# A change to a kernel

A Trainium2 kernel in raw Bass. Each change is traced through the code before it is run; then its result is given, and at the end why.

## The inputs

From the reference program:

~~~python
D_MODEL = 1024
BATCH = 1
SEQ = 256
DEPTH = 1
D_MIX = D_MODEL
HEAD_DIM = 64
NSA_HEADS = 8
NSA_KV_HEADS = 2
NSA_WIDTH = NSA_HEADS * HEAD_DIM
KV_W = NSA_KV_HEADS * HEAD_DIM
CONV_GROUPS = 8
CONV_WIDTH = D_MIX - NSA_WIDTH
CONV_K = 3
CMP_BLK = 32
CMP_STRIDE = 16
SEL_BLK = 64
SEL_TOPN = 8
WINDOW = 512
Q_BLK = 64
FORCE_SCORE = 1e4
REL_BUCKETS = 32
REL_MAX_DIST = 128
PEER_HEADS = 8
PEER_NKEYS = 128
PEER_EXPERTS = PEER_NKEYS * PEER_NKEYS
PEER_QDIM = 128
PEER_TOPK = 16
PEER_CHUNK = 128
EPS = 1e-6
IN_SIZES = (NSA_WIDTH, KV_W, KV_W, KV_W, KV_W, KV_W, KV_W, NSA_HEADS * 3,
            CONV_WIDTH, CONV_WIDTH, CONV_WIDTH)
IN_COLS = sum(IN_SIZES)
SPLIT_POINTS = tuple(int(v) for v in np.cumsum(IN_SIZES)[:-1])
ATT_HEADS = 8
ATT_HEAD_DIM = 128
ATT_WIDTH = ATT_HEADS * ATT_HEAD_DIM
MOBA_BLOCK = 256
MOBA_TOPK = 3
Q_CHUNK = 128
ROPE_THETA = 500000.0
ROPE_DIM = ATT_HEAD_DIM // 4
GDN_HEADS = 8
GDN_KDIM = 128
GDN_VDIM = 128
GDN_KWIDTH = GDN_HEADS * GDN_KDIM
def setup_inputs(seed=0):
    out = dict(first_inputs(seed))
    for name, value in second_inputs(seed + 1).items():
        if name != "x":
            out[name + "_2"] = value
    return out
def setup_inputs(seed=0):
    import zlib
    import numpy as np
    out = dict(_drawn_inputs(seed))
    spreads = {}
    factors = {'ln_ffn_g': 2.837, 'cmp_pe_k': 8.0, 'norm_attn_g': 3.153, 'norm_conv_g': 3.226}
    for name, (base, spread) in spreads.items():
        noise = np.random.default_rng([zlib.crc32(name.encode()), seed]).standard_normal(out[name].shape)
        drawn = base * np.exp(spread * noise) if base else spread * noise
        out[name] = __import__('jax').numpy.asarray(drawn.astype(out[name].dtype))
    for name, factor in factors.items():
        out[name] = (out[name] * factor).astype(out[name].dtype)
    return out
~~~

## The kernel

This version passes the check below. Parts that the changes do not touch are left out, as marked.

~~~python
import itertools
import math
from contextlib import ExitStack
import numpy as np
import concourse.bass as bass
from concourse import mybir
F32 = mybir.dt.float32
U32 = mybir.dt.uint32
ALU = mybir.AluOpType
ACT = mybir.ActivationFunctionType
AX = mybir.AxisListType.X
MUL, ADD, SUB, MAX, MIN = ALU.mult, ALU.add, ALU.subtract, ALU.max, ALU.min
P, D, S = 128, 1024, 256
# ... lines 14 to 18 left out
K_ID, K_ONE, K_UT, K_LV, K_NEG = 0, 128, 256, 384, 384 + 7 * 128
# ... lines 20 to 26 left out
V_C, V_BMOD, V_LNM, V_LNF, V_NA, V_NC, V_CW = 0, 8, 56, 64, 72, 76, 80
# ... lines 28 to 58 left out
        for after, f, args, kw, tok, inc in self.items:
# ... lines 60 to 70 left out
        self.t, self.free = t, []
# ... lines 72 to 74 left out
    def take(self):
        for _ in self.banks:
            b = self.banks[self.n % len(self.banks)]
            self.n += 1
            if b.free is not None:
                b.old, b.free = b.free, None
                return b
        raise AssertionError("no bank is free")
def build(nc, x, cst, oh, pc, cmpw, keysT, rel, rows, ab, w_mod, w_in, w_out, wq, puv,
          w_in2, wba, wbb, wo2, out, scr):
    ctx = ExitStack()
    with ctx:
# ... lines 87 to 92 left out
        PE, V, A, G, SP = (Queue(sem(n)) for n in ("s_pe", "s_dve", "s_act", "s_pool", "s_sp"))
        ps = Banks([Bank(ctx.enter_context(nc.psum_tensor(f"ps{i}", [P, 512], F32))) for i in range(8)])
        mm, tr = nc.tensor.matmul, nc.tensor.transpose
        act, cpv = nc.scalar.activation, nc.vector.tensor_copy
        tt_, ts_, stt = nc.vector.tensor_tensor, nc.vector.tensor_scalar, nc.vector.scalar_tensor_tensor
        ttr, red, rec = nc.vector.tensor_tensor_reduce, nc.vector.tensor_reduce, nc.vector.reciprocal
        K = sb("K", [P, K_END])
        PV = sb("PV", [P, V_END])
        X = sb("X", [P, 2, D])
        hT = sb("hT", [P, 8, S])
        tok2 = sb("tok2", [P, 2, D])
        acc = sb("acc", [P, 2, D])
        rowb = sb("rowb", [P, 4, D])
        abb = sb("abb", [P, 16])
        W = sb("W", [P, NSLOT, 8, 512])
        AR = sb("AR", [P, NGB * D])
        st = sb("st", [P, 64])
        modc = sb("modc", [P, 40])
        ident = K[:, K_ID:K_ID + P]
        ones = K[:, K_ONE:K_ONE + P]
        UT = K[:, K_UT:K_UT + P]
        eps = K[:, K_EPS:K_EPS + 1]
        at = [0]
        def ar(n):
            a = AR[:, at[0]:at[0] + n]
            at[0] += n
            assert at[0] <= NGB * D, at[0]
            return a
        plan = []
        for n in (0, 1, 2, 3):
# ... lines 123 to 131 stand in the diff
        for a in (4096, 5120, 4608, 5632, 6144, 6656):
            plan.append((w_in2, a, 512))
        plan += [(w_in2, 3072, 512), (w_in2, 3584, 512)]
        plan += [(w_in2, 8208, 512), (wba, 0, 512), (w_in2, 8720, 512), (wba, 512, 512)]
        plan += [(w_in2, 7168, 512), (w_in2, 7680, 512)]
        plan += [(w_in2, 9232, 512), (wbb, 0, 512), (w_in2, 9744, 512), (wbb, 512, 512)]
        plan += [(wo2, 0, 512), (wo2, 512, 512)]
        wsem = [dsem(f"s_w{i}") for i in range(NSLOT)]
        landed = {}
        def load_w(i, after=()):
            if i < len(plan):
                src, a, n = plan[i]
                for k in (0, 4):
                    landed[i] = SP.dma(nc.sync.dma_start, wsem[i % NSLOT], W[:, i % NSLOT, k:k + 4, 0:n],
                                       src[:, 8 * a + k * n:8 * a + (k + 4) * n].rearrange("p (k n) -> p k n", k=4), after=after)
        turn = [0]
        def next_w():
            i = turn[0]
            turn[0] += 1
            return i, W[:, i % NSLOT], landed[i]
        def done_w(i, tok):
            load_w(i + NSLOT, [tok])
        s_in = dsem("s_in")
        s_in2 = dsem("s_in2")
        s_in3 = dsem("s_in3")
        s_row = dsem("s_row")
        s_rows = [dsem(f"s_row{r}") for r in range(4)]
        mixT = sb("mixT", [P, 8, S])
        t_pc = A.dma(nc.scalar.dma_start, s_in, PV[:, :], pc)
# ... lines 161 to 192 left out
        R_LNF, R_POST, R_G1, R_G2 = (rowb[:, r, :] for r in range(4))
        RT = sb("RT", [P, 6 * 256])
        t_neg = V(nc.vector.memset, PT[32:33, 1, 0:8], NEG)
        b = ps.take()
        t = PE(mm, b.t[0:8, 0:383], tab, oh_sb, start=True, stop=True, after=b.old + [t_oh, t_neg])
# ... lines 198 to 200 left out
        b.free = [t]
# ... lines 202 to 204 left out
        def flip_bias():
            for q in range(4):
                b = ps.take()
                t = PE(mm, b.t[:, :], K[:, K_FLIP:K_FLIP + P], mixT[:, 2 * q:2 * q + 2, :].rearrange("p h j -> p (h j)"),
# ... lines 209 to 212 left out
        cs = st[:, 0:8]
        t_cs = A(act, cs, PV[:, V_C:V_C + 8], ACT.Silu, after=[t_pc])
        def mod_halves(b):
            parts = []
            def columns(n, buf, e, t):
                for j in range(4):
                    lhsT, one, t1 = ((buf[0:1, j * 128:j * 128 + 128], ones[0:1, 0:1], e) if j < 2 else
                                     (buf[:, j * 128:j * 128 + 128], ones[:, 0:1], t))
                    t2 = PE(mm, b.t[:, 4 * n + j:4 * n + j + 1], lhsT, one, start=True, stop=True, after=b.old + [t1, t_in])
                return t2
            for n in range(4):
                buf = hT[:, 2 * n:2 * n + 2, :].rearrange("p k t -> p (k t)")
                i, w, t_w = next_w()
                r = ps.take()
                for k in range(8):
                    tp = PE(mm, r.t[0:1, 0:256], cs[:, k:k + 1], w[:, k, 0:256], start=(k == 0), stop=(k == 7),
                            after=r.old + [t_w, t_cs])
                t = V(ts_, buf[:, 256:512], w[:, 0, 256:512], cs[:, 0:1], None, MUL, after=[t_w, t_cs])
                for k in range(1, 8):
                    t = V(stt, buf[:, 256:512], w[:, k, 256:512], cs[:, k:k + 1], buf[:, 256:512], MUL, ADD, after=[t])
                e = A(act, buf[0:1, 0:256], r.t[0:1, 0:256], ACT.Copy, after=[tp])
# ... lines 234 to 239 left out
        def mod_sum(buf, free):
            i, w, t_w = next_w()
            gtt = nc.gpsimd.tensor_tensor
            t = G(gtt, w[:, :, :], w[:, :, :], cs.unsqueeze(2).to_broadcast([P, 8, 512]), MUL, after=[t_w, t_cs])
            t = G(gtt, w[:, 0:4, :], w[:, 0:4, :], w[:, 4:8, :], ADD, after=[t])
            t = G(gtt, w[:, 0:2, :], w[:, 0:2, :], w[:, 2:4, :], ADD, after=[t])
            t = G(gtt, buf, w[:, 0, :], w[:, 1, :], ADD, after=[t] + free)
            done_w(i, t)
            return t
        def mod_cols_sum(b, c, buf, t):
            for j in range(4):
                t2 = PE(mm, b.t[:, c + j:c + j + 1], buf[:, j * 128:j * 128 + 128], ones[:, 0:1], start=True, stop=True,
                        after=b.old + [t, t_in])
            return t2
        def mod_row_mm(buf, t):
            b = ps.take()
            return b, PE(mm, b.t[:, :], ones, buf, start=True, stop=True, after=b.old + [t, t_in])
        def mod_row_add(r, n, b, t):
            o = rowb[:, r, n * 512:n * 512 + 512]
            b.free = [V(tt_, o, b.t[:, :], o, ADD, after=[t, t_rows[r]])]
            return b.free[0]
        def mod_row(r, n):
            i, w, t_w = next_w()
            b = ps.take()
            for k in range(8):
                t = PE(mm, b.t[:, :], cs[:, k:k + 1].to_broadcast([P, P]), w[:, k, :],
                       start=(k == 0), stop=(k == 7), after=b.old + [t_w, t_cs])
            done_w(i, t)
# ... lines 268 to 287 stand in the diff
            b.free = [t1]
            t2 = V(stt, sc, sc, 1.0, PV[:, g:g + 8], ADD, MUL, after=[t1])
            return sh, sc, t2
        def rms(src, n, dst, after):
            t = V(ttr, junk[:, 0:n], src, src, 1.0 / n, EPS, MUL, ADD, dst, after=after)
            t = A(act, dst, dst, ACT.Sqrt, after=[t])
            return V(rec, dst, dst, after=[t])
        def norm_x(a, rst, after_x, buf, after_buf):
            t = rms(X[:, a, :], D, rst, after_x)
            return V(ts_, buf[:, a, :], X[:, a, :], rst, None, MUL, after=[t] + after_buf)
        def tok_at(a, k):
            return tok2[:, a, k * P:k * P + P]
        def norm_T(tiles, buf, t_buf, sc, sh, after_s, both=True):
            done = []
            lo, n = tiles[0] * P, len(tiles) * P
            for k2 in range(4):
                b = ps.take()
                for kk in range(2):
                    for m, a in enumerate(tiles):
                        k = 2 * k2 + kk
                        t = PE(tr, b.t[:, kk * 256 + m * 128:kk * 256 + m * 128 + 128],
                               buf(a, k), ident, after=b.old + [t_buf[m], t_in])
                for kk in range(2):
                    k = 2 * k2 + kk
                    src, dst = b.t[:, kk * 256:kk * 256 + n], hT[:, k, lo:lo + n]
                    if both and k2 % 2 == 0:
                        if sh is None:
# ... lines 315 to 317 left out
                    elif sh is None:
                        e = A(act, dst, src, ACT.Copy, scale=sc[:, k:k + 1], after=[t] + after_s)
                    else:
                        e = A(act, dst, src, ACT.Identity, scale=sc[:, k:k + 1], bias=sh[:, k:k + 1], after=[t] + after_s)
                    done.append(e)
                b.free = [e]
            return done, t
        t_xb = [norm_x(a, st[:, 8 + a:9 + a], [t_x], tok2, []) for a in range(2)]
        b = ps.take()
        t = mod_halves(b)
        skew = bass.AP(tensor=scr.tensor, offset=0, ap=[[1, P], [384, 8], [1, 256]])
        t_sk = SP.dma(nc.sync.dma_start, s_sk, mixT[:, :, :], skew, after=[t_scr])
        for g in range(2):
            for c in (0, 2144):
                t_cw = SP.dma(nc.sync.dma_start, s_cw, cw[g * 64:g * 64 + 64, c:c + 2144], cmpw[:, c:c + 2144])
        sh1, sc1, t_m1 = mod_affine(b, t, 0, V_LNM, 0)
        t_h, t_xn = norm_T((0, 1), tok_at, t_xb, sc1, sh1, [t_m1])
        def of_k(t_r, k):
            return t_r[k:k + 1] if len(t_r) == 8 else t_r
        def feat(w, cols, rhs, t_w, t_r, b, o, m=P):
            for k in range(8):
                t = PE(mm, b.t[0:m, o:o + S], cols(w, k), rhs[:, k, :], start=(k == 0), stop=(k == 7),
                       after=b.old + [t_w] + of_k(t_r, k))
            return t
        def col(c, n=P):
            return lambda w, k: w[:, k, c:c + n]
        def token(w, c, n, rhs, a, t_w, t_r, b, o):
            for k in range(8):
                t = PE(mm, b.t[:, o:o + n], rhs[:, k, a * 128:a * 128 + 128], w[:, k, c:c + n],
# ... lines 347 to 353 stand in the diff
        i, w, t_w = next_w()
        t_q = []
        for j2 in range(2):
            b = ps.take()
            for jj in range(2):
                t = feat(w, col((2 * j2 + jj) * 128), hT, t_w, t_h, b, jj * 256)
            e = A(act, qT[:, 2 * j2:2 * j2 + 2, :], b.t[:, :].rearrange("p (j t) -> p j t", j=2), ACT.Copy, scale=0.125,
                  after=[t])
            b.free = [e]
            t_q.append(e)
        done_w(i, t)
        mod_next()
        i, w, t_w = next_w()
        t_blk = [[], []]
        for v in range(2):
            b = ps.take()
            t = feat(w, col(v * 128), hT, t_w, t_h, b, 0)
            src = b.t[:, 0:256].rearrange("p (n q) -> p q n", q=16)
            for u in range(2):
                pe = cw[:, v * 32 + u * 16:v * 32 + u * 16 + 16].unsqueeze(2).to_broadcast([P, 16, 15])
                t_blk[v].append(V(tt_, blk[:, v, u * 16:u * 16 + 16, :], src[:, :, u:u + 15], pe, ADD, after=[t, t_cw]))
            b.free = t_blk[v][-1:]
        b = ps.take()
        t = feat(w, col(256), hT, t_w, t_h, b, 0)
        t_ks = A(act, ksT, b.t[:, 0:256], ACT.Copy, after=[t])
        b.free = [t_ks]
        b = ps.take()
        for a in range(2):
            t = token(w, 384, 128, hT, a, t_w, t_h, b, 256 + a * 128)
        t_vs = A(act, vtok[:, :, 0, :], b.t[:, 256:512].rearrange("p (a d) -> p a d", a=2), ACT.Copy, after=[t])
        b.free = [t_vs]
        done_w(i, t)
        mod_next()
        t_B = flip_bias()
        i, w, t_w = next_w()
        b = ps.take()
        t = feat(w, col(0), hT, t_w, t_h, b, 0)
        t_kw = A(act, kwT, b.t[:, 0:256], ACT.Copy, after=[t])
        b.free = [t_kw]
        b = ps.take()
        for a in range(2):
            t = token(w, 128, 152, hT, a, t_w, t_h, b, a * 256)
        done_w(i, t)
        mod_next()
        src = b.t[:, :].rearrange("p (a d) -> p a d", a=2)
        t_vw = A(act, vtok[:, :, 1, :], src[:, :, 0:128], ACT.Copy, after=[t])
        t_gt = A(act, gts, src[:, :, 128:152], ACT.Sigmoid, after=[t])
        b.free = [t_gt]
        t_rows = {}
        def load_row(r, after):
            t_rows[r] = SP.dma(nc.sync.dma_start, s_rows[r], rowb[:, r, :], rows[r, :].partition_broadcast(P), after=after)
        load_row(2, [])
# ... lines 406 to 416 left out
        def compress(v):
            b = ps.take()
            for q in range(32):
                for g in range(2):
                    r = slice(g * 64, g * 64 + 64)
                    t = PE(mm, b.t[r, 0:15], cw[r, 64 + v * 2048 + q * 64:64 + v * 2048 + q * 64 + 64], blk[r, v, q, :],
# ... lines 423 to 426 left out
        def compress_k():
            b = ps.take()
            for g in range(2):
                r = slice(g * 64, g * 64 + 64)
                t = PE(mm, b.t[r, 0:15], cw[r, 64 + 4096:64 + 4160], zcmp[r, 0, 0:15], start=True, stop=True,
# ... lines 432 to 434 left out
        def compress_v():
            bs = [ps.take(), ps.take()]
            for g in range(2):
                r = slice(g * 64, g * 64 + 64)
                t = PE(mm, bs[g].t[0:15, 0:64], zcmp[r, 1, 0:15], cw[r, 64 + 4160:64 + 4224], start=True, stop=True,
# ... lines 440 to 446 left out
        Pb0, Pb1 = [tok2[:, n, :] for n in range(2)], [R_POST, R_LNF]
# ... lines 448 to 455 left out
        def cmp_s1(a):
            n = 7 if a == 0 else 15
            bs = [ps.take(), ps.take()]
            for h in range(8):
                g, j = h // 4, h % 4
                t = PE(mm, bs[g].t[:, j * 16:j * 16 + n], qT[g * 64:g * 64 + 64, j, a * 128:a * 128 + 128],
                       kcT[g * 64:g * 64 + 64, 0:n], start=True, stop=True, after=bs[g].old + t_q + [t_c["k"]])
            t_c["s", a] = bs, t
        def cmp_s2(a):
# ... lines 465 to 475 left out
            t = V(tt_, pcv, pcv, mx.unsqueeze(2).to_broadcast([P, 8, n]), SUB, after=[t])
            t_c["e", a] = A(act, pcv, pcv, ACT.Exp, after=[t])
        def cmp_s3(a):
# ... lines 479 to 486 left out
            t_c["p", a] = V(tt_, pcv, pcv, sm.unsqueeze(2).to_broadcast([P, 8, n]), MUL, after=[t])
        def add_o(a, g, lhsT, rhs, after, last):
            t = PE(mm, O[a].t[g * 64:g * 64 + 64, :], lhsT, rhs, start=not o_open[a][g], stop=last,
# ... lines 490 to 492 left out
        def cmp_turn(a, g):
            n = 7 if a == 0 else 15
            b = ps.take()
            for j in range(4):
                t = PE(tr, b.t[0:n, j * 128:j * 128 + 128], Pc[:, a, 4 * g + j, 0:n], ident, after=b.old + [t_c["p", a]])
            e = A(act, pcT[0:n, g, :], b.t[0:n, :], ACT.Copy, after=[t] + t_c.get(("o", g), []))
# ... lines 499 to 508 left out
        def scores_mm(u):
# ... lines 510 to 514 left out
            for j0 in range(0, 4, per):
                b = ps.take()
                for j in range(j0, j0 + per):
                    t = PE(mm, b.t[:, (j - j0) * nk:(j - j0) * nk + nk], qT[g * 64:g * 64 + 64, j, a * 128:a * 128 + 128],
# ... lines 519 to 536 left out
        def weigh(u):
# ... lines 538 to 542 left out
            stage[u, "e"] = V(tt_, pu_, pu_, sm2[:, u, 4:8].unsqueeze(2).to_broadcast([P, 4, nk]), MUL, after=[t])
        def turn_p(u):
# ... lines 545 to 549 left out
            for kt in range(a + 1):
                b = ps.take()
                for j in range(4):
                    t = PE(tr, b.t[:, j * 128:j * 128 + 128], pu_[:, j, kt * 128:kt * 128 + 128], ident,
                           after=b.old + [stage[u, "e"]])
                e = A(act, PT[:, u % 2, kt * 512:kt * 512 + 512], b.t[:, :], ACT.Copy, after=[t] + old)
# ... lines 556 to 568 left out
        def conv_step(j, a):
            c0, c = a * P, slice(a * P, a * P + P)
            wc = [PV[:, V_CW + r * 4 + j:V_CW + r * 4 + j + 1] for r in range(3)]
# ... lines 572 to 581 left out
        for n, dst in enumerate((cbT, ccT, None)):
            i, w, t_w = next_w()
            for j2 in range(2):
                b = ps.take()
                for jj in range(2):
                    t = feat(w, col((2 * j2 + jj) * 128), hT, t_w, t_h, b, jj * 256)
                src = b.t[:, :].rearrange("p (j t) -> p j t", j=2)
                if dst is not None:
                    e = A(act, dst[:, 2 * j2:2 * j2 + 2, :], src, ACT.Copy, after=[t])
# ... lines 591 to 595 left out
                if j2 == 1:
                    done_w(i, t)
                    mod_next()
# ... lines 599 to 605 left out
        def norm_root(key, n, src, after):
            b = ps.take()
            for j in range(4):
                t = PE(mm, b.t[:, 0:P], ones, src[:, j, :], start=(j == 0), stop=(j == 3), after=b.old + after)
# ... lines 610 to 612 left out
        def conv_mix(a):
            c = slice(a * P, a * P + P)
            n = nrm[:, a, :]
            e = V(rec, n, n, after=[t_cn["c", a]])
            for j in range(4):
                t_mk[a][4 + j] = V(stt, mixT[:, 4 + j, c], oc[:, j, c], PV[:, V_NC + j:V_NC + j + 1], n, MUL, MUL,
                                   after=[e, t_oc[a][j], t_B])
                t_mix[a].append(t_mk[a][4 + j])
        osqs = (osq0, osq0)
        rats = (nrm[:, 2, :], junk[:, 512:640])
        t_os = {}
        def attn_root(a):
            t = A(act, osqs[a], O[a].t[:, :].rearrange("p (j t) -> p j t", j=4), ACT.Square,
                  after=[stage[3 + 4 * a, "O"], stage[1 + 4 * a, "O"]] + t_c["o", 0] + t_c["o", 1] + t_jx[-1:]
                  + ([t_n[0]] if a else []))
            t_os[a] = t
            norm_root(("a", a), rats[a], osqs[a], [t])
        def attn_mix(a, free=[]):
            e = V(rec, rats[a], rats[a], after=[t_cn["a", a]])
            for j in range(4):
                t = V(stt, mixT[:, j, a * P:a * P + P], O[a].t[:, j * P:j * P + P], PV[:, V_NA + j:V_NA + j + 1],
                      rats[a], MUL, MUL, after=[e, t_os[a], t_B] + free)
                t_mk[a][j] = t
                t_mix[a].append(t)
            O[a].free = [t]
        t_mix, t_mk = [[], []], [{}, {}]
        t_mc, t_g1 = [], []
# ... lines 640 to 647 stand in the diff
        qp = mixT
        t_jx = []
        o_banks = {}
        def attn_mm(a, n, k0=0, k1=8):
            i, w, t_w = w_o[n]
            if k0 == 0:
                o_banks[a, n] = ps.take(), None
            b = o_banks[a, n][0]
            for k in range(k0, k1):
                t = PE(mm, b.t[:, :], mixT[:, k, a * P:a * P + P], w[:, k, :], start=(k == 0), stop=(k == 7),
                       after=b.old + [t_w, t_mk[a][k]])
            if k1 == 8 and a == 1:
                done_w(i, t)
            o_banks[a, n] = b, t
            t_mixfree[a] = t
        def attn_add(a, n):
            b, t = o_banks[a, n]
            o = junk[:, n * 512:n * 512 + 512]
            xs = X[:, a, n * 512:n * 512 + 512]
            e = V(tt_, o, b.t[:, :], R_G1[:, n * 512:n * 512 + 512], MUL, after=[t] + t_g1 + t_jx[-1:] + [t_cn["a", a]])
            b.free = [e]
            t_x1[a].append(V(tt_, xs, xs, o, ADD, after=[e]))
            t_jx.append(t_x1[a][-1])
        t_hx = {}
        q_bank = {}
        t_keyfree = []
# ... lines 674 to 682 left out
        def q_norm2(a, free):
# ... lines 684 to 687 left out
            t_hx[a], t_hx[a, "x"] = norm_T((a,), xnb[a], [t], sc2, sh2, [t_m2] + free, both=(a == 0))
        def q_project(a, m, js=(0, 1)):
            c = slice(a * 128, a * 128 + 128)
            i, w, t_w = w_q[m // 2]
# ... lines 692 to 694 left out
            for j in js:
                q = 2 * (m % 2) + j
                for k in range(8):
                    t = PE(mm, b.t[:, j * 128:j * 128 + 128], w[:, k, q * 128:q * 128 + 128], hT[:, k, c],
                           start=(k == 0), stop=(k == 7), after=b.old + [t_w, t_hx[a][k]])
            if js[-1] == 0:
                return
            e = A(act, qp[:, 2 * m:2 * m + 2, c], b.t[:, 0:256].rearrange("p (j t) -> p j t", j=2), ACT.Copy,
# ... lines 703 to 705 left out
            if a == 1 and m % 2:
                done_w(i, t)
        H2 = ([tok2[:, g, :] for g in range(2)],
              [mixT[:, 4 * g:4 * g + 4, :].rearrange("p k t -> p (k t)") for g in range(2)])
        def q_back(a, g, k4, free):
            c = a * 128 + g * 64
            b = ps.take()
            for kk in range(4):
                for q in range(2):
                    t = PE(mm, b.t[q * 64:q * 64 + 64, kk * 128:kk * 128 + 128], hT[:, 4 * k4 + kk, c:c + 64], ident,
                           start=True, stop=True, after=b.old + t_hx[a])
            e = A(act, H2[a][g][:, k4 * 512:k4 * 512 + 512], b.t[:, :], ACT.Copy, after=[t] + free)
            b.free = [e]
            t_h2[a].append(e)
        def key_scores(a, m):
            bs = [ps.take(), ps.take()]
            for p_ in range(2):
                for q in range(2):
                    h = 2 * m + q
                    t = PE(mm, bs[p_].t[:, q * 128:q * 128 + 128],
# ... lines 726 to 730 left out
        v16, ifl, iu = (RT[:, n * 256:n * 256 + 256].rearrange("p (h c s) -> p h c s", h=8, c=2) for n in range(3))
        iu = iu.bitcast(U32)
        cab, i12 = (RT[:, n * 256:n * 256 + 256].rearrange("p (c s) -> p c s", c=2) for n in (3, 4))
        t16, ci = RT[:, 1280:1408], RT[:, 1408:1536].bitcast(U32)
        sw = R_G2.rearrange("p (q k) -> p q k", q=4)
# ... lines 736 to 745 left out
        t_idx, t_gw = {}, {}
        t_eq = {}
        def spread(src, nh, after):
            b = ps.take()
            for q in range(2):
                for g in range(2):
                    t = PE(mm, b.t[q * 64:q * 64 + 64, g * 8 * nh:g * 8 * nh + 8 * nh], ident[:, g * 64:g * 64 + 64],
                           src.rearrange("p (m q) -> p q m", q=2)[:, q, :], start=True, stop=True, after=b.old + after)
            return b, t
        def route(a, hold):
# ... lines 756 to 758 left out
            def pieces(h0, nh, t_f, t_e):
# ... lines 760 to 767 left out
                for h in range(h0, h0 + nh):
                    t_idx[a, h] = t_new
                t = V(red, hr, g3, AX, ADD, after=[t_e])
                t = V(rec, hr, hr, after=[t])
                t = V(tt_, g3, g3, hr.unsqueeze(2).to_broadcast([P, nh, 16]), MUL, after=[t])
# ... lines 773 to 777 left out
                for h in range(h0, h0 + nh):
                    t_gw[a, h] = t
# ... lines 780 to 788 left out
            for h0, nh in groups:
# ... lines 790 to 823 left out
                for u in range(nh):
                    h = h0 + u
                    c0.append(V(tt_, cand[u].rearrange("p (i j) -> p i j", i=16),
                                v16[:, h, 0, :].unsqueeze(2).to_broadcast([P, 16, 16]),
                                v16[:, h, 1, :].unsqueeze(1).to_broadcast([P, 16, 16]), ADD, after=t_sel))
# ... lines 829 to 841 left out
                t_x = V(tt_, g3, t163[:, hs, :], t163[:, hs, 0:1].to_broadcast([P, nh, 16]), SUB, after=c3)
# ... lines 843 to 865 left out
                for c in range(2):
                    src = cab[:, c, cs_].rearrange("p (h s) -> p h s", h=nh)
                    t = V(tt_, eq, src.unsqueeze(3).to_broadcast([P, nh, 16, 16]),
                          i16.unsqueeze(1).unsqueeze(1).to_broadcast([P, nh, 16, 16]), ALU.is_equal, after=[t] + t_eq.get("hold", []))
                    yield
                    t = V(tt_, eq, eq, ifl[:, hs, c, :].unsqueeze(2).to_broadcast([P, nh, 16, 16]), MUL, after=[t])
# ... lines 872 to 882 left out
            for _ in range(3):
                for _ in range(5):
                    yield
                flush(1)
        def advance(gen, n):
            for _ in range(n):
                for _ in gen:
                    break
        qp = mixT
        conv_step(2, 0)
        conv_step(3, 0)
        turn_p(3)
        pv_(2)
        pv_(3)
        attn_root(0)
        norm_root(("c", 0), nrm[:, 0, :], cbT[:, :, 0:P], t_oc[0])
        rb = [mod_row_mm(*t_ms[4 + n]) for n in range(2)]
        attn_mix(0)
        conv_mix(0)
        for n in range(2):
            t_g1.append(mod_row_add(2, n, *rb[n]))
        attn_mm(0, 0)
        for j in range(4):
            conv_step(j, 1)
        attn_add(0, 0)
        attn_mm(0, 1)
# ... lines 909 to 925 stand in the diff
                q_back(0, g, k4, [t_hx[0, "x"]] if g == 0 else [stage[3, "T"]])
        q_project(0, 1)
        while (0, 0) not in t_idx or (0, 0) not in t_gw:
            advance(routes[0], 1)
        ring = [[n, [t_gel[0], t_gel[1], t_c["k"], t_c["v"]] + (t_mix[1] + [t_mixfree[0]] if n > 2 else [])] for n in range(5)]
        late_t = {}
        def half1():
            yield [lambda: weigh(4), lambda: scores_mm(5)]
            yield [lambda: scores_add(5), lambda: turn_p(4)]
            yield [lambda: weigh(5), lambda: pv_(4), lambda: scores_mm(6)]
            yield [lambda: scores_add(6), lambda: turn_p(5)]
            yield [lambda: weigh(6), lambda: pv_(5), lambda: q_project(0, 2)]
            yield [lambda: turn_p(6), lambda: cmp_s1(1)]
            t_keys[1] = SP.dma(nc.sync.dma_start, s_k, kT_sb[1], keys3, after=[stage[6, "T"]])
            yield [lambda: cmp_s2(1), lambda: pv_(6), lambda: scores_mm(7)]
            yield [lambda: cmp_s3(1), lambda: scores_add(7), lambda: q_project(0, 3)]
            yield [lambda: weigh(7), lambda: cmp_turn(1, 0), lambda: cmp_turn(1, 1)]
            late_t["dg"] = stage[7, "e"]
            t_dgs = [t for f in dg_free for t in f]
            t_eq["hold"] = [late_t["dg"]]
            eqbuf[0] = acc[:, 1, :].rearrange("p (h s j) -> p h s j", h=4, s=16)
            yield [lambda: turn_p(7)]
            load_row(0, [stage[7, "T"]])
            yield [lambda: pv_(7), lambda: cmp_add(1, 0), lambda: cmp_add(1, 1)]
            late_t["six"] = [stage[7, "e"]] + t_c["o", 0] + t_c["o", 1]
            ring.append([5, [stage[7, "O"]]])
# ... lines 952 to 969 left out
        def fetch(a, c):
            while (a, c // 16) not in t_idx:
                advance(routes[0], 1)
            n, free = ring.pop(0)
            return n, G.dma(nc.gpsimd.indirect_dma_start, gsem[n], GB[:, n, :], None, puv,
                            bass.IndirectOffsetOnAxis(ap=idx[:, a, c:c + 1], axis=0),
                            after=free + [t_idx[a, c // 16]])
# ... lines 977 to 980 left out
        dg_free = [[t_m2] for _ in range(NDG)]
# ... lines 982 to 985 left out
        def x2_steps(a, t_acc, free):
# ... lines 987 to 989 left out
            for n in range(2):
                c = slice(n * 512, n * 512 + 512)
                t = V(tt_, junk[:, c], E[a][n].t[:, :], R_G2[:, c], MUL, after=[t_acc[n]] + t_g2 + free)
# ... lines 993 to 998 left out
                t = V(tt_, junk[:, c], X[:, a, c], R_LNF[:, c], MUL, after=[t, t_rows[0]])
# ... lines 1000 to 1023 left out
        def qk_project(kind, a, n, free):
            if (kind, n) not in wqk:
                wqk[kind, n] = next_w()
# ... lines 1027 to 1029 left out
            if a == 1:
                done_w(i, t)
            e = A(act, rot[kind, a][:, n * 512:n * 512 + 512], b.t[:, :], ACT.Copy, after=[t] + free)
# ... lines 1033 to 1035 left out
        def qk_piece(kind, n, k0, free):
            if (kind, n) not in wqk:
                wqk[kind, n] = next_w()
# ... lines 1039 to 1042 left out
            for k in (k0, k0 + 1):
                t = PE(mm, b.t[:, :], hT[:, k, 0:P], w[:, k, :], start=(k == 0), stop=(k == 7),
                       after=b.old + [t_w_, t_hb[0][k]])
            if k0 == 6:
                e = A(act, rot[kind, 0][:, n * 512:n * 512 + 512], b.t[:, :], ACT.Copy, after=[t] + free)
                b.free = [e]
                t_rot.setdefault((kind, 0), []).append(e)
        def rope(kind, a, free):
            x3 = rot[kind, a].rearrange("p (h d) -> p h d", h=8)
            x1, x2_ = x3[:, :, 0:16], x3[:, :, 16:32]
            co = K[:, K_COS + 16 * a:K_COS + 16 * a + 16].unsqueeze(1).to_broadcast([P, 8, 16])
            si = K[:, K_SIN + 16 * a:K_SIN + 16 * a + 16].unsqueeze(1).to_broadcast([P, 8, 16])
# ... lines 1055 to 1062 left out
        t_g2 = []
        t_dot = {}
        def combine(p):
# ... lines 1066 to 1068 left out
            while (a, m // 8) not in t_gw:
                advance(routes[0], 1)
            ws = []
            for g in range(2):
# ... lines 1073 to 1075 left out
                e = A(act, w, w, ACT.Copy, scale=gwp[:, a, c:c + 1], after=[e, t_gw[a, m // 8]])
                d = (2 * p + g) % NDG
                ws.append((d, A(act, dg_at(d), fold[:, :], ACT.Copy, scale=w,
                                after=[e, t_fold] + dg_free[d] + ([late_t["dg"]] if "dg" in late_t else t_mc))))
            ends = []
            for c in range(2):
                for g in range(2):
                    n = t_dot[p, g][0]
                    d, td = ws[g]
                    e = PE(mm, E[a][c].t[64 * g:64 * g + 64, :], dg_at(d), GB[:, n, D + c * 512:D + c * 512 + 512],
# ... lines 1086 to 1093 left out
        for p in range(P):
            a, m = p // 64, p % 64
            while a == 1 and len(t_h2[1]) < 4:
                while len(t_keyfree) < 8:
                    advance(routes[0], 1)
                k = len(t_h2[1])
                q_back(1, k // 2, k % 2, [t_keyfree[7]] + t_h2[1][-1:])
                if k == 0:
                    load_row(1, [t_keyfree[7]])
            for g in range(2):
                n, t = fetch(a, 2 * m + g)
                t_dot[p, g] = n, V(ttr, GB[:, n, 0:D], GB[:, n, 0:D], H2[a][g], 1.0, 0.0, MUL, ADD,
                                   av[:, a, 2 * m + g:2 * m + g + 1], after=[t] + t_h2[a])
                t_lastdot[a] = t_dot[p, g][1]
            e = combine(p)
            u = 2 * p + 1
            for todo_ in h1:
                for f in todo_:
                    f()
                break
            advance(routes[0], 10 if p < 3 else 5 if p < 14 else 8)
            if "six" in late_t and not t_eq["open"]:
                ring.append([6, late_t.pop("six") + [t_eq["last"]]])
            if (0, 7) in t_gw and len(routes) == 1 and len(t_qp[1]) == 4:
                routes.insert(0, route(1, [t_idx[0, 7], t_gw[0, 7]]))
            if len(t_keyfree) == 8 and len(t_h2[1]) < 4:
                k = len(t_h2[1])
                q_back(1, k // 2, k % 2, [t_keyfree[7]] + t_h2[1][-1:])
                if k == 0:
# ... lines 1123 to 1132 stand in the diff
                ahead = [x2_steps(0, e_last, [])]
            if p >= 64 and ahead:
                advance(ahead[0], 1)
                if t_xb2[0] is not None and not t_hb:
                    t_, t_tp = norm_T((0,), tok_at, [t_xb2[0]], PV[:, V_PRE:V_PRE + 8], None, [])
                    t_hb.append(t_)
            if t_hb and len(qk_done) < 16:
                m, k0 = divmod(len(qk_done), 4)
                qk_done.append(qk_piece("qk"[m % 2], m // 2, 2 * k0, [t_tp, t_gw[1, 7]]))
            elif len(qk_done) == 16:
                qk_done.append(None)
                rope("q", 0, [t_x2[0]])
                rope("k", 0, t_rot["q", 0])
        assert len(qk_done) == 17
        t_gfree = [f[0] for _, f in ring]
        t_pelast = e[1]
        at[0] = 0
        gfree = t_gfree
        vA = ar(2 * D).rearrange("p (a d) -> p a d", a=2)
        qaT = ar(8 * S).rearrange("p (h t) -> p h t", h=8)
        kaT = ar(8 * S).rearrange("p (h t) -> p h t", h=8)
        oaT = ar(8 * S).rearrange("p (h t) -> p h t", h=8)
        qk = ar(16 * S).rearrange("p (h r t) -> p h r t", h=8, r=2)
        vT = ar(8 * S).rearrange("p (h t) -> p h t", h=8)
        raw = RT[:, 0:4 * 260].rearrange("p (n t) -> p n t", n=4)
        t_v = []
        t_rope, t_turn = {}, {}
        def rope_turn(kind, a):
            dst = qaT if kind == "q" else kaT
            toks = []
            for h4 in range(2):
                b = ps.take()
                for hh in range(4):
                    h = 4 * h4 + hh
                    t = PE(tr, b.t[:, hh * 128:hh * 128 + 128], rot[kind, a][:, h * 128:h * 128 + 128], ident,
                           after=b.old + t_rot[kind, a])
                e = A(act, dst[:, 4 * h4:4 * h4 + 4, a * 128:a * 128 + 128], b.t[:, :].rearrange("p (h t) -> p h t", h=4),
                      ACT.Copy, after=[t] + gfree)
# ... lines 1171 to 1177 left out
        while t_xb2[1] is None:
            advance(last, 1)
        t_xb = t_xb2[1]
        t_, t_tp = norm_T((1,), tok_at, [t_xb], PV[:, V_PRE:V_PRE + 8], None, [])
        t_hb.append(t_)
        t_hball = t_hb[0] + t_hb[1]
        advance(last, 9)
# ... lines 1185 to 1190 left out
        for n in range(2):
            i, w, t_w_ = next_w()
            for a in range(2):
                b = ps.take()
                t = token(w, 0, 512, hT, a, t_w_, t_hb[a], b, 0)
                e = A(act, vA[:, a, n * 512:n * 512 + 512], b.t[:, :], ACT.Copy, after=[t] + gfree)
                b.free = [e]
                t_v.append(e)
            done_w(i, t)
# ... lines 1200 to 1202 left out
        i, w, t_w_ = next_w()
# ... lines 1204 to 1206 left out
        done_w(i, t)
# ... lines 1208 to 1212 left out
        e = V(tt_, t2(0), src[:, :, 8:16], abb[:, 8:16].unsqueeze(1).to_broadcast([P, 2, 8]), ADD, after=[t, t_beta, t_row])
        b.free = [e]
# ... lines 1215 to 1226 left out
        t_g = V(stt, t2(6), t2(5), -1.0, abb[:, 0:8].unsqueeze(1).to_broadcast([P, 2, 8]), MUL, MUL, after=[e1, t_ea])
        gl = t2(6)
        Gt = t2(7)
        t_pad = V(nc.vector.memset, raw[:, :, 0:3], 0.0, after=gfree + [t_gw[1, 7]])
# ... lines 1231 to 1233 left out
        def conv_block(n, fill):
            i, w, t_w_ = next_w()
            for j in range(4):
                b = ps.take()
                t = feat(w, col(j * 128), hT, t_w_, t_hball, b, 0)
                if j == 3:
                    done_w(i, t)
                c = 4 * n + j
                r = c % 4
                e = A(act, raw[:, r, 3:259], b.t[:, 0:256], ACT.Copy, after=[t, t_pad] + rfree[r])
# ... lines 1244 to 1246 left out
                wc = [PV[:, V_CW2 + u * 24 + c:V_CW2 + u * 24 + c + 1] for u in range(4)]
# ... lines 1248 to 1259 left out
        def m_scores(u):
# ... lines 1261 to 1263 left out
            t = PE(mm, b.t[:, 0:nk], qaT[:, h, a * 128:a * 128 + 128], kaT[:, h, 0:nk], start=True, stop=True,
# ... lines 1265 to 1275 left out
        def m_turn(u):
            a, h = munits[u]
            b = ps.take()
            for kt in range(a + 1):
                t = PE(tr, b.t[:, kt * 128:kt * 128 + 128], Pm[:, u % NB, kt * 128:kt * 128 + 128], ident,
# ... lines 1281 to 1287 left out
        def m_pv(u):
            a, h = munits[u]
            b = ps.take()
            for kt in range(a + 1):
                t = PE(mm, b.t[:, 0:128], vA[:, kt, h * 128:h * 128 + 128], PTm[:, u % NB, kt, :],
                       start=(kt == 0), stop=(kt == a), after=b.old + [st2[u, "t"]] + t_v)
            st2[u, "O"] = t
            t = A(act, oaT[:, h, a * 128:a * 128 + 128], b.t[:, 0:128], ACT.Copy, after=[t] + gfree)
# ... lines 1296 to 1321 left out
        def l2_sums(h):
            b = ps.take()
            for q in range(4):
                t = PE(mm, b.t[:, q:q + 1], sqv[:, h % 4, q * 128:q * 128 + 128], ones[:, 0:1], start=True, stop=True,
# ... lines 1326 to 1328 left out
        def l2_diag(h):
            t = V(rec, l2r[:, h, :], l2r[:, h, :], after=[t_l2[h]])
            t_l2[h] = V(tt_, sqv[:, h % 4, :].rearrange("p (q t) -> p q t", q=4), ident.unsqueeze(1).to_broadcast([P, 4, P]),
                        l2r[:, h, :].unsqueeze(2).to_broadcast([P, 4, P]), MUL, after=[t])
        def l2_spread(h):
            b = ps.take()
            t = PE(mm, b.t[:, :], ones, sqv[:, h % 4, :], start=True, stop=True, after=b.old + [t_l2[h]])
# ... lines 1336 to 1348 left out
        t = PE(mm, b.t[:, 0:16], UT, tiny[:, 6, :], start=True, stop=True, after=b.old + [t_g])
        t_G = V(cpv, tiny[:, 7, :], b.t[:, 0:16], after=[t])
        b.free = [t_G]
# ... lines 1352 to 1359 left out
        def za_step(n):
            if n % 2 == 0:
                late["w"] = next_w()
# ... lines 1363 to 1366 left out
            if n % 2 == 1:
                done_w(i, t)
# ... lines 1369 to 1377 left out
        kG1 = R_G2.rearrange("p (h i) -> p h i", h=8)
        dec = RT[:, 0:1024].rearrange("p (n h i) -> p n h i", n=2, h=4)
# ... lines 1380 to 1382 left out
        for a in range(2):
            for g4 in range(2):
# ... lines 1385 to 1387 left out
                for hh, h in enumerate(hs):
                    t = PE(mm, b.t[:, hh * 128:hh * 128 + 128], gl[:, a, h:h + 1].to_broadcast([P, P]), UT,
# ... lines 1390 to 1397 left out
                t_dec = V(tt_, dd, dd, UT.unsqueeze(1).to_broadcast([P, 4, P]), MUL, after=[e])
# ... lines 1399 to 1404 left out
                else:
                    bk = ps.take()
                    for hh, h in enumerate(hs):
                        t = PE(tr, bk.t[:, hh * 128:hh * 128 + 128], qk[:, h, 0, 0:128], ident, after=bk.old + t_qk[h])
# ... lines 1409 to 1413 left out
                for h2 in range(2):
                    bk = ps.take()
                    for q in range(2):
                        h = 4 * g4 + 2 * h2 + q
                        t = PE(mm, bk.t[:, q * 256:q * 256 + 256], qk[:, h, 0, a * 128:a * 128 + 128],
# ... lines 1419 to 1430 left out
                for hh, h in enumerate(hs):
                    t = PE(tr, bk.t[:, hh * 128:hh * 128 + 128], vT[:, h, a * 128:a * 128 + 128], ident,
                           after=bk.old + [t_cv[16 + h]])
                e = A(act, vB[:, a, 4 * g4:4 * g4 + 4, :], bk.t[:, :].rearrange("p (h e) -> p h e", h=4), ACT.Copy,
# ... lines 1435 to 1448 left out
        def mask(l):
            return K[:, K_LV + l * 128:K_LV + l * 128 + 128].unsqueeze(1).to_broadcast([P, 4, P])
        for n in range(4):
# ... lines 1452 to 1455 left out
            t = V(tt_, tt4, ident.unsqueeze(1).to_broadcast([P, 4, P]), CT[:, n], SUB,
# ... lines 1457 to 1460 left out
            for hh in range(4):
                p_ = PE(tr, b.t[:, hh * 128:hh * 128 + 128], Tt[:, 4 * n + hh, :], ident, after=b.old + [t])
            e = A(act, Tm[:, 4 * n:4 * n + 4, :], b.t[:, :].rearrange("p (h i) -> p h i", h=4), ACT.Copy, after=[p_])
# ... lines 1464 to 1471 left out
        def gate_steps(src_T, t_src, first):
            for n in range(2):
                ig, wg, t_wg = next_w()
                ib, wb, t_wb = next_w()
                for j2 in range(2):
# ... lines 1477 to 1483 left out
                    if j2 == 1:
                        done_w(ig, t)
# ... lines 1486 to 1493 left out
                    if j2 == 1:
                        done_w(ib, t)
# ... lines 1496 to 1507 left out
        def run_filler():
            advance(fill_gen, 1)
        def cells(l):
            return (slice(0, 64), slice(64, 128)) if l < 6 else (slice(0, 128),)
        def product(l, lhsT, rhs, after):
            b = ps.take()
            for hh in range(4):
                for c in cells(l):
                    p_ = PE(mm, b.t[c, hh * 128 + c.start:hh * 128 + c.stop], lhsT[c, hh, c], rhs[c, hh, c],
# ... lines 1517 to 1527 left out
        for l in range(1, 7):
            xs = []
            for n in range(4):
# ... lines 1531 to 1533 left out
                b.free = [A(act, x4[c, :, c], src[c, :, c], ACT.Copy, after=[p_]) for c in cells(l)]
# ... lines 1535 to 1547 left out
        advance(fill_gen, 99)
        zbT = AR[:, 2 * D:4 * D].rearrange("p (h t) -> p h t", h=8)
        t_zb = []
        def zb_step(n):
            if n % 2 == 0:
                late["w"] = next_w()
# ... lines 1554 to 1557 left out
            if n % 2 == 1:
                done_w(i, t)
# ... lines 1560 to 1567 left out
        def new_values(a, g4, rhs, after):
            n = 2 * a + g4
            b = ps.take()
            for hh in range(4):
                t = PE(mm, b.t[:, hh * 128:hh * 128 + 128], Tt[:, 4 * n + hh, :], rhs[:, hh, :], start=True, stop=True,
                       after=b.old + state[n] + after)
            e = V(tt_, vn[:, n], b.t[:, :].rearrange("p (h e) -> p h e", h=4),
                  bd[:, a, 4 * g4:4 * g4 + 4].unsqueeze(2).to_broadcast([P, 4, P]), MUL, after=[t, t_beta])
# ... lines 1576 to 1580 left out
        def finish_o(b, t, a, g4):
# ... lines 1582 to 1589 left out
            if g4 == 1:
# ... lines 1591 to 1594 left out
                t_on.append(V(tt_, o, o, q.unsqueeze(2).to_broadcast([P, 8, P]), MUL, after=[e]))
# ... lines 1596 to 1599 left out
        for g4 in range(2):
            b = ps.take()
            for hh in range(4):
                h = 4 * g4 + hh
                t = PE(mm, b.t[:, hh * 128:hh * 128 + 128], kdec[:, h, :], vn[:, g4, hh, :], start=True, stop=True,
                       after=b.old + [t_vn[0, g4], t_kd[g4]])
            t_s1[g4] = A(act, S1[:, 4 * g4:4 * g4 + 4, :], b.t[:, :].rearrange("p (h e) -> p h e", h=4), ACT.Copy, after=[t])
            b.free = [t_s1[g4]]
        for g4 in range(2):
            b = ps.take()
            for hh in range(4):
                h = 4 * g4 + hh
                t = PE(mm, b.t[:, hh * 128:hh * 128 + 128], QTv[0][:, h, :], vn[:, g4, hh, :], start=True, stop=True,
# ... lines 1613 to 1615 left out
        for g4 in range(2):
            b = ps.take()
            for hh in range(4):
                h = 4 * g4 + hh
                t = PE(mm, b.t[:, hh * 128:hh * 128 + 128], kG1[:, h, :], S1[:, h, :], start=True, stop=True,
# ... lines 1621 to 1627 left out
        for g4 in range(2):
            b = ps.take()
            for hh in range(4):
                h = 4 * g4 + hh
                PE(mm, b.t[:, hh * 128:hh * 128 + 128], qk[:, h, 1, 128:256], S1[:, h, :], start=True, stop=False,
                   after=b.old + [t_qd[g4], t_s1[g4]])
                t = PE(mm, b.t[:, hh * 128:hh * 128 + 128], QTv[1][:, h, :], vn[:, 2 + g4, hh, :], start=False, stop=True,
# ... lines 1635 to 1640 left out
        for h2 in range(4):
            b = ps.take()
            for q in range(4):
                h, a = 2 * h2 + q // 2, q % 2
                t = PE(tr, b.t[:, q * 128:q * 128 + 128], ob[:, 8 * a + h, :], ident, after=b.old + t_on)
            o = obT[:, 2 * h2:2 * h2 + 2, :].rearrange("p h t -> p (h t)")
            e = V(stt, o, b.t[:, :], PV[:, V_GN:V_GN + 1], o, MUL, MUL,
# ... lines 1648 to 1650 left out
        advance(gate_steps(obT, t_obT, False), 99)
        ow = tok2
        wo = [next_w(), next_w()]
        s_out = dsem("s_out")
        ends = []
        for a in range(2):
# ... lines 1657 to 1668 left out
            for n in range(2):
                c = slice(n * 512, n * 512 + 512)
                o = ow[:, a, c]
                t = V(stt, o, bs[n].t[:, :], r, R_POST[:, c], MUL, MUL, after=[e, t_rows[1]])
# ... lines 1673 to 1724 left out
def kernel(**inputs):
# ... lines 1726 to 1752 left out
    ins = [("x", a["x"][0]), ("cst", k), ("oh", onehot), ("pc", pc), ("cmpw", cmpw), ("keysT", keysT),
           ("rel", a["rel_table"]), ("rows", rows), ("ab", ab), ("w_mod", slabs(a["w_mod"][0])),
# ... lines 1755 to 1770 left out
~~~

## The check

Each version is built for the chip and then run in the instruction-level simulator with its race detector on. The run must end, and the outputs must be finite and agree with the reference within bounds. A version can fail by a data race, a semaphore race, a deadlock, NaN or inf, wrong values, a read of memory that it has not written, or a refusal by the build. The simulator fills memory that was never written with NaN and refuses most reads of bytes that still belong to an earlier tile.

## Change 1, to the kernel above

~~~diff
--- before.py
+++ after.py
@@ -123,9 +123,8 @@
             plan.append((w_mod, n * 512, 512))
         for (a, n), m in zip(((0, 512), (512, 512), (1024, 280), (1304, 512), (1816, 512), (2328, 512)), (6, 7, 8, 9, 4, 5)):
             plan += [(w_in, a, n), (w_mod, m * 512, 512)]
+        plan += [(w_mod, 10 * 512, 512), (w_mod, 11 * 512, 512)]
         plan += [(w_out, 0, 512), (w_out, 512, 512), (wq, 0, 512), (wq, 512, 512)]
-        for n in (10, 11):
-            plan.append((w_mod, n * 512, 512))
         for a in (0, 1024, 512, 1536, 2048, 2560):
             plan.append((w_in2, a, 512))
         plan.append((w_in2, 8192, 16))
@@ -268,20 +267,14 @@
             o = rowb[:, r, n * 512:n * 512 + 512]
             b.free = [V(tt_, o, b.t[:, :], o, ADD, after=[t, t_rows[r]])]
             return b.free[0]
-        def mod_row_pieces(r):
-            for n in range(2):
-                i, w, t_w = next_w()
-                b = ps.take()
-                for k in range(8):
-                    t = PE(mm, b.t[:, :], cs[:, k:k + 1].to_broadcast([P, P]), w[:, k, :],
-                           start=(k == 0), stop=(k == 7), after=b.old + [t_w, t_cs])
-                    if k % 2:
-                        yield
-                done_w(i, t)
-                o = rowb[:, r, n * 512:n * 512 + 512]
-                b.free = [V(tt_, o, b.t[:, :], o, ADD, after=[t, t_rows[r]])]
-                t_g2.append(b.free[0])
-                yield
+        def spread_g2(n, after):
+            b = ps.take()
+            for j in range(4):
+                t = PE(mm, b.t[:, j * 128:j * 128 + 128], g2c[:, 4 * n + j:4 * n + j + 1].to_broadcast([P, P]), ident,
+                       start=True, stop=True, after=b.old + [t_g2c])
+            e = A(act, R_G2[:, n * 512:n * 512 + 512], b.t[:, :], ACT.Copy, after=[t] + after)
+            b.free = [e]
+            t_g2.append(e)
         def mod_affine(b, t, b0, g, at_):
             sh, sc = modc[:, at_:at_ + 8], modc[:, at_ + 8:at_ + 16]
             t1 = V(tt_, modc[:, at_:at_ + 16], b.t[:, 0:16], PV[:, V_BMOD + b0:V_BMOD + b0 + 16], ADD, after=[t, t_pc])
@@ -347,7 +340,7 @@
                        start=(k == 0), stop=(k == 7), after=b.old + [t_w] + of_k(t_r, k))
             return t
         t_ms = []
-        ms_buf = [RT[:, 512 * n:512 * n + 512] for n in range(3)] + [R_POST[:, 0:512], R_POST[:, 512:1024], R_LNF[:, 0:512]]
+        ms_buf = [RT[:, 512 * n:512 * n + 512] for n in range(3)] + [R_POST[:, 0:512], R_POST[:, 512:1024], R_LNF[:, 0:512]] + [R_G2[:, 512 * n:512 * n + 512] for n in range(2)]
         def mod_next():
             n = len(t_ms)
             t_ms.append((ms_buf[n], mod_sum(ms_buf[n], [])))
@@ -640,8 +633,10 @@
         s_k = dsem("s_k")
         kT_sb = (hT[:, :, P:2 * P], R_POST.rearrange("p (h k) -> p h k", h=8))
         keys3 = keysT.rearrange("p (h k) -> p h k", h=8)
+        mod_next()
         t_keys = {0: SP.dma(nc.sync.dma_start, s_k, kT_sb[0], keys3, after=[t_cv[n, j2] for n in range(3) for j2 in range(2)] + t_q
                             + [t_ks, t_vs, t_kw, t_vw] + t_blk[0] + t_blk[1])}
+        mod_next()
         w_o = [next_w(), next_w()]
         w_q = [next_w(), next_w()]
         t_x1, t_qp, t_h2, t_mixfree = [[], []], [[], []], [[], []], [None, None]
@@ -909,17 +904,22 @@
         b2 = ps.take()
         for n in range(4):
             t_mc.append(mod_cols_sum(b2, 4 * n, *t_ms[n]))
+        for n in range(2):
+            t_mg2 = mod_cols_sum(b2, 16 + 4 * n, *t_ms[6 + n])
         attn_add(0, 1)
         norm_root(("c", 1), nrm[:, 1, :], cbT[:, :, P:2 * P], t_oc[1])
         q_norm1(0)
-        sh2, sc2, t_m2 = mod_affine(b2, t_mc[3], 24, V_LNF, 16)
+        sh2, sc2, t_m2 = mod_affine(b2, t_mg2, 24, V_LNF, 16)
+        g2c = modc[:, 32:40]
+        t_g2c = V(tt_, g2c, b2.t[:, 16:24], PV[:, V_BMOD + 40:V_BMOD + 48], ADD, after=[t_mg2, t_pc])
+        b2.free = b2.free + [t_g2c]
         q_norm2(0, [])
         scores_mm(4)
         q_project(0, 0)
         conv_mix(1)
         t_fold = V(tt_, fold[:, :], ident[:, 0:64], ident[:, 64:128], ADD, after=[t_in])
         scores_add(4)
-        routes = [route(0, [])]
+        routes = [route(0, [t_mg2])]
         advance(routes[0], 1)
         for g in range(2):
             for k4 in range(2):
@@ -1123,10 +1123,9 @@
                     load_row(1, [t_keyfree[7]])
             if (1, 7) in t_gw and len(routes) == 2:
                 routes.append(None)
-                load_row(3, [t_idx[1, 7], t_gw[1, 7]])
-                rows2 = mod_row_pieces(3)
+                spread_g2(0, [t_idx[1, 7], t_gw[1, 7]])
             elif len(routes) == 3 and len(t_g2) < 2:
-                advance(rows2, 1)
+                spread_g2(1, [t_idx[1, 7], t_gw[1, 7]])
             if p == 63:
                 e_last = e
             if p >= 63 and len(t_g2) == 2 and t_xb2[0] is None and not ahead:
~~~

### Trace

**Step 1. Hunks in order.**
- Plan: w_mod columns 10 and 11 move from after wq to before w_out.
- `mod_row_pieces` goes. `spread_g2(n, after)` takes one bank, runs four matmuls of `g2c` columns against `ident`, and an ACT copy fills half of R_G2.
- `ms_buf` gains entries 6 and 7, the halves of R_G2 (row 3 of rowb).
- Two more `mod_next()` calls stand around the `t_keys[0]` DMA.
- Bank b2 gets columns 16 to 23. `mod_affine` waits on `t_mg2`. `g2c = modc[:, 32:40]` is written. `b2.free` is extended. `route(0, [t_mg2])` replaces `route(0, [])`.
- In the expert loop, `load_row(3)` and the pieces become two `spread_g2` calls.

**Step 2. Does each consumer get its own slab?**
Four halves take plan indices 0 to 3. Six pairs take 4 to 15, with w_mod in the order 6, 7, 8, 9, 4, 5. Now 16 and 17 are w_mod 10 and 11, 18 and 19 are w_out, and 20 and 21 are wq. The code calls `mod_next()` after q, after the compression block, after the window block, and once in each of three conv trips, which makes six calls. The two new calls therefore take 16 and 17, then `w_o` takes 18 and 19, and `w_q` takes 20 and 21. From 22 on the plan is unchanged, and two removed `next_w()` calls match two added ones. The orders agree.

**Step 3. Is `landed[i]` set whenever `next_w` runs?**
`done_w(i)` loads `i + NSLOT`, and NSLOT is not printed. Before, four slabs 16 to 19 were taken with done calls up to 15, so NSLOT is at least 4. Now 18 to 21 are taken with done calls up to 17, and 17 + 4 = 21. In the expert loop the first qk slabs are 22 to 25. With NSLOT 4 they need 18 to 21 done, which `attn_mm` and `q_project` do at a == 1; qk starts only after p = 64. The keys exist.

**Step 4. Can the SP queue block itself?**
The first new `mod_next` puts `load_w(16 + NSLOT)` on SP, waiting for the Pool product tree on slab 16. That slab's own load was queued when slab 16 − NSLOT was released, which is earlier on SP. Next comes the keys DMA, waiting on ACT and Vector tokens already issued, then the load behind slab 17. Every wait points backward, so there is no cycle.

**Step 5. Pool writes R_G2 with `free` empty. Who else touches row 3 that early?**
Printed users of R_G2 are `sw` (route's scratch), `mod_row_pieces` (gone), `x2_steps` and the much later `kG1`. `Pb1` takes R_POST and R_LNF, and R_G1 is row 2. The row 3 load was issued only in the expert loop. No earlier printed user exists; lines 161 to 192 and 406 to 416 are left out and cannot be checked. The Pool operands are SBUF only, as the Trainium skill's PSUM page requires, and the tree is elementwise with tokens between its steps, so the cross-core hazard does not arise.

**Step 6. Are the partial sums still there when PE reads them?**
`mod_cols_sum(b2, 16 + 4*n, *t_ms[6 + n])` reads them after the Pool token. The next writer is route(0) through `sw`. Its hold list now carries `t_mg2`, though its use sits in lines 756 to 758. Independently of that, `mod_affine` waits `[t_mg2, t_pc]` on Vector. Vector is a strict FIFO, so every Vector instruction of route(0), issued later, starts after that wait. An ACT write for keys would need projected q, hence `norm_T` with `after_s` containing `t_m2`. Both paths are behind `t_mg2`.

**Step 7. Bank b2.**
Columns used are 0 to 15 and then 16 to 19 and 20 to 23. Each matmul is a single start/stop group. A later `first_mm` clears bits and not data, by the Trainium skill's PSUM page, so earlier columns survive. `t_mg2` is the last PE write, after `t_mc[3]` in PE order, and matmuls complete in program order. The `mod_affine` read and the `t_g2c` read both wait on it, so no PE write meets a Vector read in that bank. `mod_affine` sets `b.free = [t1]`; the next lines add `t_g2c` before any `take()`. The next owner waits for both readers.

**Step 8. Is the value right?**
In column c + j, partition m holds the sum over partitions of `buf[:, j*128+m]`, which is gate element n·512 + j·128 + m. Chunk 10·512 = 5120 = 40·128, so the bias columns `V_BMOD + 40 : V_BMOD + 48` match; V_BMOD is 8 and V_LNM is 56, leaving 48 columns. In `spread_g2`, out[m, n'] = Σk g2c[k]·ident[k, n'] = g2c[n'], on every partition. For n = 1, j = 3 the column is 7 and the target is 896 to 1023. This equals the old row if `rows[3]` was the plain bias, which lines 1726 to 1752 do not show; the old code added that row unscaled to the same product, which fits.

**Step 9. `modc[:, 32:40]`: is it in bounds, and does anyone else own it?**
modc is 40 wide. `mod_affine` uses 0 to 15 and 16 to 31. No printed line uses 32 to 39. The writer `t_g2c` precedes the reader, which waits on `t_g2c`. The broadcast `lhsT` has the same form as `cs[:, k:k+1].to_broadcast([P, P])`. Everything is fp32; the destination is [P, 512], one 2 KiB bank.

**Step 10. Does `spread_g2` overwrite live scratch?**
It waits on `t_idx[1, 7]` and `t_gw[1, 7]`, the end of route(1). They were issued before it, so ACT cannot hang on them. `x2_steps` reads R_G2 after `t_g2`, which now holds two ACT tokens. `t_g2 = []` is bound before the loop. On the first trip routes grows to 3 and half 0 goes out; on the next trip `elif len(routes) == 3 and len(t_g2) < 2` sends half 1; the third trip finds length 2 and stops. The old generator took about ten trips, so `ahead` can only start at the same p or sooner, still no earlier than 63. `x2_steps(0)` waits for `e_last` of p = 63. The tok2 rewrite waits on `t_lastdot[0]`, the last of Vector's reads. `rot` writes wait on `t_gw[1, 7]` and `t_tp`.

**Step 11. Leftovers of the removed block.**
`t_rows[3]` had its only printed reader in `mod_row_add(r, ...)`, called with r = 2, and in the removed code. Semaphore `s_rows[3]` is merely unused. The bank formerly held across yields is no longer held, so bank pressure falls.

**Step 12. Weighing.**
No printed line yields a fault. The riskiest new access is the long residence of the gate sums in R_G2 from the conv phase until the column sums. It is closed behind by the `t_mg2` wait in `mod_affine`, and in front only by the absence of a printed user. What remains is an unseen user of row 3 or of modc 32 to 39. The forecast is a pass.

Verdict before the run: it passes the check (chance of passing: 85 in 100).

### Result

The version passed the check. It also gave the right result on a Trainium2 chip.

## Why change 1 passed

A near version failed with a data race:

~~~text
PsumBankConflict: PSUM bank conflict (core 0): DVE READ(ps5) and the earlier PE WRITE(ps5) both use PSUM bank 5, partitions 0-31, and nothing orders them: the earlier instruction is PE instruction #497 and engine DVE is only synchronized with PE instructions through #489.
Prior Instruction I-630 :  PE Matmult out=[dt.float32@ps5_set+23:[[512, 128], [1, 1]]] in=[dt.float32@K_set+128:[[1618, 128], [1, 1]], dt.float32@rowb_set+3968:[[4096, 128], [1, 128]]] start_tensor_calc=True stop_tensor_calc=True tile_size=(128, 128) tile_position=(0, 0)  update:S[s_pe]++1
[cut]
~~~

From that version to this one:

~~~diff
--- before.py
+++ after.py
@@ -910,5 +910,5 @@
         norm_root(("c", 1), nrm[:, 1, :], cbT[:, :, P:2 * P], t_oc[1])
         q_norm1(0)
-        sh2, sc2, t_m2 = mod_affine(b2, t_mc[3], 24, V_LNF, 16)
+        sh2, sc2, t_m2 = mod_affine(b2, t_mg2, 24, V_LNF, 16)
         g2c = modc[:, 32:40]
         t_g2c = V(tt_, g2c, b2.t[:, 16:24], PV[:, V_BMOD + 40:V_BMOD + 48], ADD, after=[t_mg2, t_pc])
~~~

The easiest place to break is bank `b2`. `mod_cols_sum` now puts eight more matmuls into it, in columns 16 to 23, after the sixteen that end at `t_mc[3]`. `mod_affine` then reads columns 0 to 15 on Vector. The columns are disjoint, but a bank conflict goes by bank and quadrant, as the Trainium skill's PSUM page says. Waiting for the data alone is therefore too early: the last PE write into the bank must be finished.

The line that holds is `sh2, sc2, t_m2 = mod_affine(b2, t_mg2, 24, V_LNF, 16)`. PE matmuls complete in program order, so `t_mg2` also covers the first sixteen.

The near version passed `t_mc[3]` there. Its message has Vector synchronized through PE #489 and the write at #497, a gap of eight, exactly the added matmuls. The named write goes to `ps5_set+23` from `rowb_set+3968`: 3 × 1024 + 512 + 384, the last block of the last half (n = 1, j = 3). The printed part of the message gives no id for the read. It is the `tt_` in `mod_affine`: only its wait differs between the two versions, and the `g2c` read waits on `t_mg2` in both.

In the kernel before the change, `t_mc[3]` was the last PE write into `b2`, so the same wait sufficed. `b2.free = b2.free + [t_g2c]` keeps the bank from its next owner until both reads are over.

The trace in hindsight. The forecast was right. Step 7 decided it: `t_mg2` is the last PE write, and both Vector reads of the bank wait on it. One detail of step 11 is false: `mod_row(r, n)`, whose last lines stand in the diff, also reads `t_rows[r]`, so `mod_row_add` and the removed code were not the only printed readers. No printed line calls `mod_row`, so the conclusion stands. Recounted: eight added matmuls; rowb row 3 starts at 3072 and its last block at 3968; plan indices 16 and 17 feed the two new `mod_next()` calls; bias columns start at 5120 / 128 = 40.

Steps 5 and 9 rested on left-out lines for the absence of another user of row 3 and of `modc[:, 32:40]`, and step 8 on the unprinted content of `rows[3]`. The simulator pass and the right result on the chip settle these doubts for this version. Step 7 concludes that no PE write meets a Vector read in that bank, but does not spell out that this is why columns 0 to 15, complete earlier, must wait too.

To carry over. When matmuls are added to a PSUM bank that another engine already reads, check that every read of the same bank and quadrant that follows them waits for the last of the added writes, even where the columns read were complete earlier.
